# A change to a kernel

A Trainium2 kernel in raw Bass. Each change is traced through the code before it is run; then its result is given, and at the end why.

## The inputs

From the reference program:

~~~python
D_MODEL = 1024
BATCH = 1
SEQ = 256
DEPTH = 2
N_META = 16
N_HEADS = 16
N_KV_HEADS = 4
HEAD_DIM = 64
GROUP = N_HEADS // N_KV_HEADS
WINDOW = 128
BLOCK = 128
ATTN_SCALE = 1.0 / math.sqrt(HEAD_DIM)
Q_DIM = N_HEADS * HEAD_DIM
KV_DIM = N_KV_HEADS * HEAD_DIM
QKV_DIM = Q_DIM + 2 * KV_DIM
NEG_INF = -1e30
NUM_BUCKETS = 32
MAX_EXACT = NUM_BUCKETS // 2
MAX_DISTANCE = 128
RWKV_HEAD = 64
RWKV_HEADS = D_MODEL // RWKV_HEAD
D_DECAY_LORA = 64
D_AAA_LORA = 64
D_GATE_LORA = 160
GN_EPS = 64e-5
D_FF = int(round(8 * D_MODEL / 3 / 256)) * 256
N_EXPERTS = 8
TOP_K = 2
D_FF_EXPERT = 7 * D_MODEL // 2
ALPHA = (2 * DEPTH) ** 0.25
BETA = (8 * DEPTH) ** -0.25
LN_EPS = 1e-5
N_ATTN = (DEPTH + 1) // 2
N_RWKV = DEPTH // 2
kernel_name = "hybrid_swa_sink_rwkv7_moe_deepnorm"
~~~

The reference program's inputs, by name, type and shape:

~~~text
x: float32 [1, 256, 1024]
meta_tokens: float32 [16, 1024]
rel_bias: float32 [32, 16]
ln_mix_g: float32 [2, 1024]
ln_mix_b: float32 [2, 1024]
ln_ffn_g: float32 [2, 1024]
ln_ffn_b: float32 [2, 1024]
attn_w_qkv: float32 [1, 1024, 1536]
attn_b_qkv: float32 [1, 1536]
attn_sinks: float32 [1, 16]
attn_w_o: float32 [1, 1024, 1024]
rwkv_mu: float32 [1, 6, 1024]
rwkv_w0: float32 [1, 1024]
rwkv_w1: float32 [1, 1024, 64]
rwkv_w2: float32 [1, 64, 1024]
rwkv_a0: float32 [1, 1024]
rwkv_a1: float32 [1, 1024, 64]
rwkv_a2: float32 [1, 64, 1024]
rwkv_g1: float32 [1, 1024, 160]
rwkv_g2: float32 [1, 160, 1024]
rwkv_k_k: float32 [1, 1024]
rwkv_k_a: float32 [1, 1024]
rwkv_r_k: float32 [1, 16, 64]
rwkv_w_rkv: float32 [1, 3, 1024, 1024]
rwkv_lnx_g: float32 [1, 1024]
rwkv_lnx_b: float32 [1, 1024]
rwkv_w_o: float32 [1, 1024, 1024]
ffn_w_gu: float32 [1, 1024, 5632]
ffn_w_down: float32 [1, 2816, 1024]
moe_router: float32 [1, 1024, 8]
moe_w_gu: float32 [1, 8, 1024, 7168]
moe_w_down: float32 [1, 8, 3584, 1024]
~~~

## The kernel

This version passes the check below. Parts that the changes do not touch are left out, as marked.

~~~python
from contextlib import ExitStack
import numpy as np
import concourse.bass as bass
from concourse import mybir
from concourse.alu_op_type import AluOpType as ALU
F32, I32 = mybir.dt.float32, mybir.dt.int32
F32R = mybir.dt.float32r
ACT = mybir.ActivationFunctionType
AX = mybir.AxisListType
P = 128
D = 1024
KC = D // P
N_META, SEQ = 16, 256
T = N_META + SEQ
HEADS, KV_HEADS, HD = 16, 4, 64
WINDOW = 128
D_FF, D_FFE, EXPERTS = 2816, 3584, 8
FT, FTE = D_FF // P, D_FFE // P
ALPHA = 4 ** 0.25
# ... lines 20 to 22 left out
TILES = 16
# ... lines 24 to 27 left out
SL_RKV = SL_DN + FT * KC // TILES
SL_O2 = SL_RKV + 12
SL_MOE = SL_O2 + 4
# ... lines 31 to 43 left out
CH = 64
N_CH = 1 + SEQ // CH
START = [0] + [N_META + CH * i for i in range(SEQ // CH)]
TEXT = slice(N_META, T)
# ... lines 48 to 55 left out
def recurrence_order():
# ... lines 57 to 74 left out
    for c in range(N_CH):
# ... lines 76 to 79 left out
        if c + 1 < N_CH:
            ahead = [("first", c + 1)] + [("level", c + 1, i) for i in range(len(levels_of(c + 1)))]
# ... lines 82 to 92 left out
def tokens_of(c):
    return CH if c else N_META
# ... lines 95 to 101 left out
R_BANK = [0, 1, 2, 3, 2, 3, 0, 1]
GROUP = 512
GROUPS = D_FFE // GROUP
SL_GROUP = 4
CAP = 96
TOKENS = T - N_META
TT = TOKENS // P
# ... lines 109 to 115 stand in the diff
def gn_out(k):
    return GN_ROOT + (2 * k + 3 if k < KC - 1 else 2 * KC)
LN_READY = 10
FRONT = 6
ARENA = 28800
SPARE = 2432
SL_YN, SL_SCATTER, SL_ADDED = 1, (1, 3), (3, 5)
SL_SLOTS, SL_PUT = 0, 1
EARLY = 2
MASKS = ["low2", "low2T", "upper_eq", "upper"] + [f"off{b}" for b in LEVELS] + ["eye64"]
def build(nc, A, OUT):
    ctx = ExitStack()
    with ctx:
        def sb(name, shape, dtype=F32):
            return ctx.enter_context(nc.sbuf_tensor(name, shape, dtype))
        def sem(name):
            return ctx.enter_context(nc.semaphore(name))
        ring = sb("ring", [P, SLOTS, TILES * P])
        h = sb("h", [P, KC, T])
        with nc.sbuf_tensor("z", [P, KC, T], F32) as z, nc.sbuf_tensor("sq", [P, KC, T], F32) as sq:
# ... lines 136 to 138 left out
        eye = sb("eye", [P, P])
# ... lines 140 to 145 left out
        with nc.sbuf_tensor("arena", [P, ARENA], F32) as arena, nc.sbuf_tensor("spare", [P, SPARE], F32) as spare:
            pass
        def rounded(name, start, shape):
            with ExitStack() as place:
                if start:
                    place.enter_context(nc.sbuf_tensor(f"before_{name}", [P, start], F32R))
                return place.enter_context(nc.sbuf_tensor(name, shape, F32R))
        PS = ctx.enter_context(nc.psum_tensor("PS", [P, 8, 512], F32))
# ... lines 154 to 242 left out
        hn_hi = rounded("hn_hi", 0, [P, TT, D])
        hn_lo = rounded("hn_lo", TT * D, [P, TT, D])
# ... lines 245 to 249 left out
        put = sb("put", [P, EXPERTS, TOKENS], F32R)
        gates_hl = sb("gates_split", [P, TT, 2, EXPERTS], F32R)
        ones = sb("ones", [P, P])
        taken = [0]
        def next_of(*shape):
            taken[0] += int(np.prod(shape))
            return carve(taken[0] - int(np.prod(shape)), *shape, memory=experts)
# ... lines 257 to 262 stand in the diff
        cmp_b = next_of(TT, EXPERTS, EXPERTS)
        before = next_of(EXPERTS, EXPERTS)
        sel = next_of(TT, EXPERTS)
        ex = next_of(TT, EXPERTS)
        top = next_of(TT)
        gates = next_of(TT, EXPERTS)
        place = next_of(TT, EXPERTS)
        slot_gate = next_of(EXPERTS)
        most = next_of(1)
        places = next_of(PASSES * CAP + P)
        numbers = places[:, 0:PASSES * CAP]
        tri = places[:, PASSES * CAP:PASSES * CAP + P]
        sq_flat = sq_r[:, :, :].rearrange("p k t -> p (k t)")
        pick = sq_flat[:, 0:TT * EXPERTS * CAP].rearrange("p (t e c) -> p t e c", t=TT, e=EXPERTS)
# ... lines 277 to 289 left out
        hn_ps, hn_hi_set, hn_split = sem("tokens_T_in_psum"), sem("tokens_T_rounded"), sem("tokens_T_split")
# ... lines 291 to 297 left out
        s_router = sem("router_loaded")
# ... lines 299 to 310 left out
        zsum = [sem(f"residual{i}_added") for i in range(4)]
# ... lines 312 to 314 left out
        ln_act = [sem(f"ln{i}_scalar_steps") for i in range(4)]
# ... lines 316 to 327 left out
        rt_pe, rt_dve, rt_act = sem("router_products"), sem("router_vector_steps"), sem("router_scalar_steps")
        picked = sem("picks_built")
# ... lines 330 to 336 left out
        def _(sp):
# ... lines 338 to 340 left out
            for j in range(SLOTS):
# ... lines 342 to 344 left out
                sp.dma_start(ring[:, j, :], A["slabs"][j, :, :]).then_inc(loaded[j], 16)
# ... lines 346 to 351 left out
            for n in range(N_SLABS // SLOTS * SLOTS, N_SLABS):
                sp.wait_ge(slab_taken, n - SLOTS + 1)
                sp.dma_start(ring[:, n % SLOTS, :], A["slabs"][n, :, :]).then_inc(loaded[n % SLOTS], 16)
            sp.wait_ge(rt_dve, RT_FLAG)
# ... lines 356 to 364 left out
            for k in range(0, KC, 2):
                sp.wait_ge(ln_act[3], LN_READY + k + 1)
                sp.dma_start(OUT[:, k:k + 2, :], h[:, k:k + 2, N_META:T]).then_inc(s_out, 16)
            sp.wait_ge(s_out, 16 * KC // 2)
        @block.gpsimd
        def _(pool):
            pool.dma_start(bv[0:1, :], A["b_v"]).then_inc(s_bv, 16)
            pool.dma_start(sinks[:, :], A["sinks"].broadcast_to([P, HEADS])).then_inc(s_sinks, 16)
            pool.dma_start(vec[:, :], A["vecs"]).then_inc(s_early, 16)
            pool.dma_start(eye[:, :], A["squares"][:, 0:P]).then_inc(s_early, 16)
# ... lines 375 to 380 left out
            for t, (q0, qn, kn) in enumerate(Q_TILES):
                at = 1
                for s, k0, k1 in KEYS[t]:
                    src = bass.AP(tensor=scratch.tensor, offset=s * LINE + T - q0 - qn + k0,
                                  ap=[[1, qn], [2 * LINE, HEADS], [1, k1 - k0]])
                    pool.dma_start(bias_of(t)[0:qn, :, at:at + k1 - k0], src).then_inc(s_bias[t], 16)
                    at = at + k1 - k0
            pool.wait_ge(qkv_kept, KEPT_V)
            for tile, row, source, first, n in V_ROWS:
                rows = v_tail if source == 4 else vn[:, source, :]
                pool.dma_start(vn[row:row + n, tile, :], rows[first:first + n, :]).then_inc(s_vrows, 16)
# ... lines 392 to 411 left out
            def sum_front(l):
                cols = columns_of(l)
                pool.wait_ge(zsum[l], 2)
                pool.tensor_tensor(out=sq[:, KC - 1, cols], in0=z[:, 0, cols], in1=z[:, 1, cols], op=ALU.add)\
                    .then_inc(z_front[l], 1)
                for m in range(2, FRONT):
                    pool.wait_ge(zsum[l], m + 1)
# ... lines 419 to 431 left out
            for part, c, *level in order:
# ... lines 433 to 436 left out
                if part == "first":
                    for g in range(2):
                        at = (slice(None), slice(4 * g, 4 * g + 4), slice(0, n))
# ... lines 440 to 442 left out
                    for g in range(2):
                        at = (slice(None), slice(4 * g, 4 * g + 4), slice(0, n))
# ... lines 445 to 447 left out
                elif part == "level":
                    for g in range(2):
                        at = (slice(None), slice(4 * g, 4 * g + 4), slice(0, n))
                        if len(levels_done) >= 2:
                            pool.wait_ge(c_pe, PT[("u", *levels_done[-2], g)])
                        pool.tensor_tensor(out=otm[len(levels_done) % 2][at], in0=ltm[q][at],
                                           in1=mask(f"off{LEVELS[level[0]]}"), op=ALU.mult).then_inc(c_pool, 1)
                    levels_done.append((c, level[0]))
                elif part == "x" and c:
                    at = (slice(None), slice(None), slice(START[c], START[c] + n))
                    pool.tensor_tensor(out=z[at], in0=r_[at], in1=k_[at], op=ALU.mult).then_inc(rk_steps, 1)
                    pool.wait_ge(rk_steps, c)
                    pool.tensor_tensor(out=z[at], in0=z[at], in1=v_all("r_k", n), op=ALU.mult).then_inc(rk_set, 1)
# ... lines 461 to 465 left out
            pool.wait_ge(slab_used, SL_MOE)
            pool.dma_start(router[:, :, :], A["router"]).then_inc(s_router, 16)
            pool.dma_start(before[:, :, :], A["before"]).then_inc(s_router, 16)
            pool.dma_start(places, A["places"][:, 0:PASSES * CAP + P]).then_inc(s_router, 16)
            pool.dma_start(ones[:, :], A["places"][:, PASSES * CAP + P:]).then_inc(s_router, 16)
        @block.tensor
        def _(pe):
# ... lines 473 to 501 left out
            def layer_norm(l):
                cols = columns_of(l)
                if l < 3:
# ... lines 505 to 508 left out
                    for k in range(FRONT, KC):
                        pe.wait_ge(zsum[l], k + 1)
                        mm = pe.matmul(PS[:, 0, cols], ones_d[:, :], z[:, k, cols], start=False, stop=k == KC - 1)
                    mm.then_inc(ln_pe[l], 1)
                for k in range(KC):
                    pe.wait_ge(ln_act[l], k + 1)
# ... lines 515 to 564 left out
            def transposes(u):
# ... lines 566 to 570 left out
                for p in range(2):
                    for i, (_, n) in enumerate(parts):
                        at = qn * (len(parts) * p + i)
# ... lines 574 to 645 left out
            for i, (name, m) in enumerate(ITEMS):
                at = slice(P * m, P * (m + 1))
# ... lines 648 to 677 left out
            for i in range(3):
                for n in range(SL_RKV + 4 * i, SL_RKV + 4 * (i + 1)):
                    base = SL_RKV + 4 * i
# ... lines 681 to 704 left out
            def group_norm():
                pe.wait_ge(c_dve, len(DV))
                for m in range(KC):
                    pe.wait_ge(c_act, AV["y", N_CH - 1, 0, m // 4])
                    pe.matmul(PS[:, m, TEXT], mean_head[:, :], r_[:, m, TEXT], start=True, stop=True).then_inc(gn_pe, 1)
# ... lines 710 to 717 left out
            def per_head(g, b, n_out, width, *pairs, col=0):
                for m in range(4 * g, 4 * g + 4):
                    at = col + CH * (m - 4 * g)
# ... lines 721 to 756 left out
            for part, c, *level in order:
# ... lines 758 to 819 left out
                elif part[:-1] == "bonus":
# ... lines 821 to 827 left out
                    for m in range(4):
                        mm = pe.matmul(PS[:, m, TEXT], same_head[:, :], z[:, 4 * i + m, TEXT], start=True, stop=True)
                    mm.then_inc(c_pe, 1)
                else:
                    for g in range(2):
                        per_head(g, 6, 64, CH, (by_token(bnat[q], c, CH), by_token(sam, c, CH)),
                                 (by_token(knat[q], c, CH), by_token(vnat[q], c, CH)))
            group_norm()
            pe.wait_ge(gn_dve, gn_scaled(1))
# ... lines 837 to 873 stand in the diff
                            mm = pe.matmul(PS[:, 2 * (j % 4) + i, 0:HALF], rows[:, t, P * k:P * k + P],
                                           pick[:, t, 4 * half:4 * half + 4, :].rearrange("p e c -> p (e c)"),
                                           start=t == 0, stop=t == TT - 1)
                        mm.then_inc(done, 1)
            def gates_of_slots(o):
                pe.wait_ge(rt_dve, RT_GATES)
                for e in range(EXPERTS):
                    for t in range(TT):
                        mm = pe.matmul(PS[0:CAP, 4, 2 * EXPERTS * e:2 * EXPERTS * (e + 1)], pick[:, t, e, :],
                                       gates_hl[:, t, :, :].rearrange("p i e -> p (i e)"), start=t == 0, stop=t == TT - 1)
                mm.then_inc(slots_ps, 1)
            def slots_to_tokens(o):
                pe.wait_ge(slots_kept, o + 1)
                for e in range(EXPERTS):
                    for t in range(TT):
                        mm = pe.transpose(PS[0:CAP, 4 + e // 2, TOKENS * (e % 2) + P * t:TOKENS * (e % 2) + P * (t + 1)],
                                          pick[:, t, e, :].bitcast(F32), eye[:, :])
                mm.then_inc(put_ps, 1)
            def scatter(q, e, part):
# ... lines 893 to 896 left out
                elif part:
                    pe.wait_ge(zsum[3], 4 * q + 3)
                for m in range(4 * part, 4 * part + 4):
                    out = PS[:, bank + m % 4 // 2, TOKENS * (m % 2):TOKENS * (m % 2 + 1)]
# ... lines 901 to 903 left out
            def products_by_half(n, b, pieces):
                w = lambda x, c: x[:, b, GROUP * c:GROUP * (c + 1)]
                pe.wait_ge(hi_set, n + 1)
                for half in range(2):
# ... lines 908 to 916 left out
                    mm.then_inc(slab_used if half else out_half, 1)
            def sums_of_last_norm(added):
                for k in range(KC):
                    pe.wait_ge(zsum[3], added + k // 2 + 1)
                    mm = pe.matmul(PS[:, 0, TEXT], ones_d[:, :], z[:, k, TEXT], start=k == 0, stop=k == KC - 1)
                return mm
            def expert(o, q, e):
                def hidden_transposed(g):
# ... lines 925 to 927 left out
                    elif g == 0 and e:
                        pe.wait_ge(zsum[3], 4 * q + 1)
# ... lines 930 to 938 left out
                for i in range(SL_EXPERT):
                    g, part = i // SL_GROUP, i % SL_GROUP
                    at = slice(CAP * e, CAP * (e + 1))
# ... lines 942 to 957 left out
                    if e == EXPERTS - 1 and i == SL_EXPERT - 1:
                        products_by_half(SL_EXPERT * q + (SL_MOE + i), (SL_MOE + i) % 2, pieces)
                    else:
                        products(SL_EXPERT * q + (SL_MOE + i), (SL_MOE + i) % 2, GROUP, pieces, tokens_stay=True)
# ... lines 962 to 968 left out
                    if i >= 5 and (i - 5) % SL_GROUP == 0 and (i - 5) // SL_GROUP < GROUPS:
                        hidden_transposed((i - 5) // SL_GROUP)
            gather(0)
            for e in range(EXPERTS):
                expert(0, e, e)
            scatter(EXPERTS - 1, EXPERTS - 1, 0)
            scatter(EXPERTS - 1, EXPERTS - 1, 1)
# ... lines 976 to 982 stand in the diff
                        expert(i, EXPERTS * i + e, e)
                    scatter(EXPERTS * i + (EXPERTS - 1), EXPERTS - 1, 0)
                    scatter(EXPERTS * i + (EXPERTS - 1), EXPERTS - 1, 1)
                sums_of_last_norm(4 * EXPERTS * PASSES - 3).then_inc(summed_again, 1)
            layer_norm(3)
        @block.scalar
        def _(act):
            def round_slab(n):
# ... lines 991 to 994 left out
                act.activation(w_hi[:, n % 2, :], ring[:, n % SLOTS, :], ACT.Copy).then_inc(hi_set, 1)
            def round_quarter(n, i):
# ... lines 997 to 1000 left out
                act.activation(quarter(w_hi[:, n % 2, :], i), quarter(ring[:, n % SLOTS, :], i), ACT.Copy)\
                   .then_inc(hi_set if i == 3 else part_hi, 1)
            def layer_norm(l):
                cols = columns_of(l)
                for k in range(KC):
                    act.wait_ge(ln_dve[l], k + 1)
                    act.activation(sq[:, k, cols], z[:, k, cols], ACT.Square).then_inc(ln_act[l], 1)
                act.wait_ge(ln_dve[l], 9)
                act.activation(rstd[:, cols], rstd[:, cols], ACT.Sqrt).then_inc(ln_act[l], 1)
# ... lines 1010 to 1014 left out
                for k in range(KC):
                    act.wait_ge(ln_dve[l], 11 + k)
                    act.activation(h[:, k, cols], z[:, k, cols], ACT.Identity, bias=v_of(f"b{l}", k))\
                       .then_inc(ln_act[l], 1)
            act.wait_ge(s_h0, 16)
            for k in range(KC):
                act.activation(sq_r[:, k, :], h[:, k, :], ACT.Copy).then_inc(h_hi_set, 1)
# ... lines 1022 to 1030 left out
            act.activation(kx_last[:, :, 0:17], kx[:, :, 0:17], ACT.Copy).then_inc(qkv_kept, 1)
            act.activation(kx_last[:, :, 17:KN_MAX], kx[:, :, 65:T + 1], ACT.Copy).then_inc(qkv_kept, 1)
# ... lines 1033 to 1050 left out
            def keep_out(w):
# ... lines 1052 to 1054 left out
                act.activation(o_hi[:, m:m + 2, q0:q0 + qn],
                               PS[:, 4 + w % 2, 0:2 * qn].rearrange("p (m q) -> p m q", m=2), ACT.Copy).then_inc(o_kept, 1)
# ... lines 1057 to 1085 left out
            def round_hidden(f):
                act.wait_ge(gu_free, f + 3)
                act.activation(dh_hi[:, f, :], dh[:, f % 2, :], ACT.Copy).then_inc(dense_hi, 1)
# ... lines 1089 to 1100 left out
            def round_mix(i, ks):
                for k in ks:
                    act.wait_ge(mixed, 24 + 8 * i + k + 1)
                    act.activation(mix_hi[i][:, k, :], mix[i][:, k, :], ACT.Copy).then_inc(mix_hi_set, 1)
# ... lines 1105 to 1109 left out
            act.activation(hidden[64:128, 0, :], PS[64:128, 4, 0:T], ACT.Copy).then_inc(l1_kept, 1)
# ... lines 1111 to 1118 left out
            for j in range(12):
# ... lines 1120 to 1122 left out
                if j < 8:
                    act.wait_ge(slab_used, n + 1)
                    for m in (2 * j % 8, 2 * j % 8 + 1):
                        act.activation((v_, k_)[j // 4][:, m, :], PS[:, m, 0:T], ACT.Copy).then_inc(rkv_kept, 1)
                if j in (0, 1):
                    round_mix(1, range(4 * j, 4 * j + 4))
                if j == 4:
                    act.wait_ge(pre_dve, PRE["scan1"])
                    act.activation(e1[:, :, :], cum[:, :, :], ACT.Exp, scale=-DECAY).then_inc(pre_act, 1)
                if j in (5, 6):
                    round_mix(2, range(4 * (j - 5), 4 * (j - 5) + 4))
                if j == 5:
                    act.wait_ge(pre_act, PRE_A["e1"])
                    act.activation(em[:, :, :], cum[:, :, :], ACT.Exp, scale=DECAY).then_inc(pre_act, 1)
# ... lines 1137 to 1155 left out
            for part, c, *level in order:
                n, q = tokens_of(c), c % 2
                i = level[0] if level else 0
                at = {"x": 4, "sa": 6, "y": 4, "level": 0, "first": 2}.get(part)
# ... lines 1160 to 1165 left out
                for g in range(2):
                    heads = slice(4 * g, 4 * g + 4)
                    act.wait_ge(c_pe, PT[name, c, i, g])
                    rows = PS[:, at + g, 0:256].rearrange("p (m t) -> p m t", m=4)
                    if part == "first":
# ... lines 1171 to 1177 left out
                    act.activation(out, rows, ACT.Copy).then_inc(c_act, 1)
                    kept = kept + 1
                if part == "level" and c == N_CH - 1 and i >= 2:
                    act.wait_ge(c_pe, PT["s", N_CH - 2, 0, 1])
                    for j in ((), (), (0, 1), (2,), (3,))[i]:
                        round_quarter(SL_O2, j)
            assert kept == len(AV)
            for m in range(KC):
                act.wait_ge(gn_dve, GN_NORMED + m)
                act.activation(sq[:, m, TEXT], r_[:, m, TEXT], ACT.Square).then_inc(gn_act, 1)
            act.wait_ge(gn_dve, GN_SUM)
            act.activation(rstd[0:HEADS, TEXT], rstd[0:HEADS, TEXT], ACT.Sqrt).then_inc(gn_act, 1)
            round_slab(SL_O2 + 1)
# ... lines 1191 to 1197 stand in the diff
                for t in range(TT):
                    act.wait_ge(hn_ps, TT * o + (t + 1))
                    act.activation(hn_hi[:, t, :].rearrange("p (b c) -> p b c", b=2), PS[:, 2 * t:2 * t + 2, :],
                                   ACT.Copy).then_inc(hn_hi_set, 1)
            def keep_gathered(o):
                for j in range(JOBS):
                    half, k = divmod(j, KC)
                    act.wait_ge(x_hi_ps, JOBS * o + (j + 1))
                    act.activation(x_hi[:, k, HALF * half:HALF * (half + 1)], PS[:, 2 * (j % 4), 0:HALF],
                                   ACT.Copy).then_inc(x_hi_kept, 1)
            def round_expert_slab(q, i):
                n = SL_MOE + i
                act.wait_ge(loaded[n % SLOTS], 96 * q + 16 * (n // SLOTS + 1))
                act.wait_ge(hi_free, SL_EXPERT * q + (n - 1))
                act.wait_ge(slab_taken, SL_EXPERT * q + (n - 1))
                act.activation(w_hi[:, n % 2, :], ring[:, n % SLOTS, :], ACT.Copy).then_inc(hi_set, 1)
            def expert(o, q, e):
                for i in range(SL_EXPERT):
                    if e or i >= EARLY:
                        round_expert_slab(q, i)
                    if e and i == SL_YN:
                        round_out(q - 1, e - 1)
                    if i % SL_GROUP == 3 and i // SL_GROUP < GROUPS:
                        g = i // SL_GROUP
                        act.wait_ge(slab_used, SL_EXPERT * q + (SL_MOE + SL_GROUP * g + 2))
# ... lines 1223 to 1225 left out
                    if e == 0 and i == SL_PUT + 2:
                        act.wait_ge(put_ps, o + 1)
                        for c in range(2):
                            act.activation(put[0:CAP, 4 * c:4 * c + 4, :].rearrange("p (b e) t -> p b (e t)", b=2),
                                           PS[0:CAP, 4 + 2 * c:6 + 2 * c, :], ACT.Copy).then_inc(put_kept, 1)
                    if i % SL_GROUP == 3 and 1 <= i // SL_GROUP <= GROUPS:
                        g = i // SL_GROUP - 1
                        act.wait_ge(hidT_ps, GROUPS * q + (g + 1))
                        act.activation(hid_hi[:, 4 * g:4 * g + 4, :].rearrange("p k c -> p (k c)"),
                                       PS[:, 4 + g % 2, 0:4 * CAP], ACT.Copy).then_inc(hid_hi_set, 1)
            def round_out(q, e, o=None):
                for i in range(2):
                    if i == 0 and o is not None:
                        act.wait_ge(out_half, o + 1)
                    else:
# ... lines 1241 to 1249 stand in the diff
            act.activation(sge[:, 0:1], ex[:, 0, 0:1], ACT.Sigmoid)
            keep_gathered(0)
            for e in range(EXPERTS):
                expert(0, e, e)
            round_out(EXPERTS - 1, EXPERTS - 1, 0)
            act.wait_ge(rt_dve, RT_FLAG)
            with act.If(act.value_load(flag[0:1, 0:1]) > 0):
                with act.Fori(1, PASSES) as i:
                    for j in range(EARLY):
                        round_expert_slab(EXPERTS * i, j)
# ... lines 1260 to 1266 left out
        def _(dve):
            class Steps:
                def __init__(self, s, n=0):
                    self.s, self.n = s, n
                def step(self, ins):
                    self.n = self.n + 1
                    ins.then_inc(self.s, 1)
                    dve.wait_ge(self.s, self.n)
                def mark(self, ins):
                    self.n = self.n + 1
                    ins.then_inc(self.s, 1)
            tt = lambda o, a, b, op=ALU.mult: dve.tensor_tensor(out=o, in0=a, in1=b, op=op)
            def split_slab(n):
# ... lines 1280 to 1282 left out
                tt(w_lo[:, n % 2, :], ring[:, n % SLOTS, :], w_hi[:, n % 2, :].bitcast(F32), ALU.subtract)\
                    .then_inc(slab_taken, 1)
            def left(lo, x, hi, wait, value, done):
                dve.wait_ge(wait, value)
                tt(lo, x, hi.bitcast(F32), ALU.subtract).then_inc(done, 1)
            def residual(l, base, chunks, cols=slice(0, T)):
                slabs = KC * chunks // TILES
                for n in range(slabs):
                    dve.wait_ge(slab_used, base + n + 1)
                    for m in range(KC):
# ... lines 1293 to 1299 stand in the diff
                dve.wait_ge(ln_pe[l], 1)
                dve.wait_ge(zsum[l], 8 if l < 3 else 4 * EXPERTS + 1)
                cols = columns_of(l)
                for k in range(KC):
                    s.mark(dve.tensor_tensor(out=z[:, k, cols], in0=z[:, k, cols], in1=PS[:, 0, cols], op=ALU.subtract))
                dve.wait_ge(ln_pe[l], 2)
                s.mark(dve.tensor_scalar(rstd[:, cols], PS[:, 1, cols], LN_EPS, None, ALU.add))
                dve.wait_ge(ln_act[l], 9)
                s.step(dve.reciprocal(rstd[:, cols], rstd[:, cols]))
                for k in range(KC):
                    s.mark(dve.scalar_tensor_tensor(out=z[:, k, cols], in0=z[:, k, cols], scalar=v_of(f"g{l}", k),
                                                    in1=rstd[:, cols], op0=ALU.mult, op1=ALU.mult))
# ... lines 1312 to 1316 left out
            def split_normed(k):
                dve.wait_ge(h_hi_set, KC + k + 1)
                dve.wait_ge(ln_dve[0], 11 + k)
                dve.scalar_tensor_tensor(out=h_lo[:, k, :], in0=z[:, k, :], scalar=v_of("b0", k),
                                         in1=h_hi[:, k, :].bitcast(F32), op0=ALU.add, op1=ALU.subtract).then_inc(h_split, 1)
# ... lines 1322 to 1348 left out
            for t, (q0, qn, kn) in enumerate(Q_TILES):
                dve.tensor_copy(bias_of(t)[0:qn, :, 0:1], sinks[0:qn, :].unsqueeze(2)).then_inc(s_sink_cols, 1)
# ... lines 1351 to 1376 left out
            for f in range(FT):
# ... lines 1378 to 1381 left out
                tt(gu[:, :], sg[:, :], PS[:, 2 * (f % 2), 0:T]).then_inc(dense_gate, 1)
                dve.wait_ge(dense_gate, f + 1)
                tt(dh[:, f % 2, :], gu[:, :], PS[:, 2 * (f % 2) + 1, 0:T]).then_inc(gu_free, 1)
# ... lines 1385 to 1387 left out
            dve.wait_ge(ln_act[0], LN_READY + 7)
# ... lines 1389 to 1391 left out
            def shift(k):
                dve.wait_ge(ln_act[1], LN_READY + k)
                tt(z[:, k, 1:T], h[:, k, 0:T - 1], h[:, k, 1:T], ALU.subtract)
                s.mark(dve.tensor_scalar(z[:, k, 0:1], h[:, k, 0:1], -1.0, None, ALU.mult))
            def mixture(out, name, k):
                dve.scalar_tensor_tensor(out=out[:, k, :], in0=z[:, k, :], scalar=v_of(name, k),
                                         in1=h[:, k, :], op0=ALU.mult, op1=ALU.add).then_inc(mixed, 1)
# ... lines 1399 to 1430 left out
            def keep_r(m):
                dve.wait_ge(pre_act, PRE_A["e1"])
                dve.memset(r_[:, m, 0:N_META], 0.0)
                tt(r_[:, m, TEXT], PS[:, R_BANK[m], TEXT], e1[:, m, TEXT]).then_inc(r_kept, 1)
# ... lines 1435 to 1508 left out
            def step(ins):
                ins.then_inc(c_dve, 1)
                steps.append(ins)
# ... lines 1512 to 1517 left out
            for part, c, *level in order:
# ... lines 1519 to 1523 left out
                def one(g, product, out, a, b=None, op=ALU.mult, width=n):
                    def half(x):
# ... lines 1526 to 1532 left out
                if part == "first":
                    at = MASKS.index("upper_eq")
# ... lines 1535 to 1576 left out
            gn.mark(dve.reciprocal(rstd[0:HEADS, TEXT], rstd[0:HEADS, TEXT]))
            def scale(k):
                dve.wait_ge(gn_pool, k + 1)
                dve.wait_ge(gn_pe, KC + 2 + k)
                gn.mark(dve.scalar_tensor_tensor(out=r_[:, k, TEXT], in0=gated_y[:, k, TEXT], scalar=v_of("lnx_g", k),
                                                 in1=PS[:, k, TEXT], op0=ALU.mult, op1=ALU.mult))
                assert gn.n == gn_scaled(k)
            def split_output(k):
                dve.wait_ge(gn_dve, gn_out(k))
                left(out_lo[:, k, TEXT], r_[:, k, TEXT], out_hi[:, k, TEXT], out_hi_set, k + 1, out_split)
            scale(0)
            for k in range(KC):
                if k + 1 < KC:
                    scale(k + 1)
                dve.wait_ge(gn_dve, gn_scaled(k))
                gn.mark(tt(r_[:, k, TEXT], r_[:, k, TEXT], z[:, k, TEXT], ALU.add))
                assert gn.n == gn_out(k)
                if k:
                    split_output(k - 1)
            split_output(KC - 1)
            split_slab(SL_O2 + 1)
            residual(2, SL_O2, KC, TEXT)
            layer_norm(2)
            def split_expert_slab(q, i):
                n = SL_MOE + i
                dve.wait_ge(hi_set, SL_EXPERT * q + (n + 1))
# ... lines 1603 to 1614 stand in the diff
            s.step(tt(cmp_b[:, :, :, :], other, own, ALU.is_equal))
            s.step(tt(cmp_b[:, :, :, :], cmp_b[:, :, :, :], before[:, :, :].unsqueeze(1).broadcast_to(four)))
            s.step(tt(cmp_a[:, :, :, :], other, own, ALU.is_gt))
            s.step(tt(cmp_a[:, :, :, :], cmp_a[:, :, :, :], cmp_b[:, :, :, :], ALU.add))
            s.step(dve.tensor_reduce(out=sel[:, :, :], in_=cmp_a[:, :, :, :], axis=AX.X, op=ALU.add))
            s.step(dve.tensor_scalar(sel[:, :, :], sel[:, :, :], 2.0, None, ALU.is_lt))
            assert s.n == RT_SEL
            two = [P, TT, EXPERTS]
# ... lines 1623 to 1655 stand in the diff
            s.step(dve.reciprocal(top[:, :], top[:, :]))
            s.step(tt(gates[:, :, :], gates[:, :, :], top[:, :].unsqueeze(2).broadcast_to(two)))
            s.step(dve.tensor_copy(gates_hl[:, :, 0, :], gates[:, :, :]))
            s.step(tt(gates_hl[:, :, 1, :], gates[:, :, :], gates_hl[:, :, 0, :].bitcast(F32), ALU.subtract))
            assert s.n == RT_GATES
            def keep_slot_gates(o):
                dve.wait_ge(slots_ps, o + 1)
                at = 2 * EXPERTS + 1
                dve.tensor_copy(slot_gate[0:CAP, :], PS[0:CAP, 4, 0:at * EXPERTS - EXPERTS:at]).then_inc(pads, 1)
                dve.wait_ge(pads, o + 1)
                tt(slot_gate[0:CAP, :], slot_gate[0:CAP, :], PS[0:CAP, 4, EXPERTS:at * EXPERTS:at], ALU.add)\
                    .then_inc(slots_kept, 1)
            def split_out(q, e):
                for i in range(2):
                    at = slice(GROUP * i, GROUP * (i + 1))
                    dve.wait_ge(yn_rounded, 2 * q + (i + 1))
                    dve.scalar_tensor_tensor(out=yn_lo[0:CAP, at], in0=PS[0:CAP, 6 + i, :], scalar=slot_gate[0:CAP, e:e + 1],
                                             in1=yn_hi[0:CAP, at].bitcast(F32), op0=ALU.mult, op1=ALU.subtract)\
                       .then_inc(yn_split, 1)
            def add_out(q, part, bank=4):
                dve.wait_ge(scattered, 2 * q + (part + 1))
                for i in range(2):
                    m = 4 * part + 2 * i
                    at = z[:, m:m + 2, N_META:T]
                    tt(at, at, PS[:, bank + i, :].rearrange("p (m t) -> p m t", m=2), ALU.add).then_inc(zsum[3], 1)
            def expert(o, q, e):
                for i in range(SL_EXPERT):
                    if e or i >= EARLY:
                        split_expert_slab(q, i)
# ... lines 1685 to 1691 left out
                    if i % SL_GROUP == 0 and 0 <= g < GROUPS:
                        dve.wait_ge(gated, GROUPS * q + (g + 1))
                        tt(gue[0:CAP, :], sge[0:CAP, :], PS[0:CAP, 2 * (g % 2), :]).then_inc(gate_used, 1)
                    if i % SL_GROUP == 1 and 0 <= g < GROUPS:
                        dve.wait_ge(gate_used, GROUPS * q + (g + 1))
                        dve.wait_ge(slab_used, SL_EXPERT * q + (SL_MOE + SL_GROUP * g + 4))
                        tt(hid_rows[0:CAP, g % 2, :], gue[0:CAP, :], PS[0:CAP, 2 * (g % 2) + 1, :])\
                            .then_inc(rows_set, 1)
                    if i % SL_GROUP == 3 and 0 <= g < GROUPS:
                        dve.wait_ge(hid_hi_set, GROUPS * q + (g + 1))
                        tt(hid_lo[:, 4 * g:4 * g + 4, :].rearrange("p k c -> p (k c)"), PS[:, 4 + g % 2, 0:4 * CAP],
# ... lines 1703 to 1709 stand in the diff
            add_out(EXPERTS - 1, 0)
            add_out(EXPERTS - 1, 1, 6)
            with dve.If(dve.value_load(flag[0:1, 0:1]) > 0):
# ... lines 1713 to 1720 stand in the diff
                    split_out(EXPERTS * i + (EXPERTS - 1), EXPERTS - 1)
                    add_out(EXPERTS * i + (EXPERTS - 1), 0)
                    add_out(EXPERTS * i + (EXPERTS - 1), 1, 6)
                dve.wait_ge(summed_again, 1)
                dve.wait_ge(zsum[3], 4 * EXPERTS * PASSES + 1)
            layer_norm(3)
def slabs_of(tiles):
# ... lines 1728 to 1743 left out
def constants():
# ... lines 1745 to 1752 left out
    eye = np.eye(P, dtype=np.float32)
# ... lines 1754 to 1761 left out
    before = np.broadcast_to((np.arange(8)[None, :] < np.arange(8)[:, None]).astype(np.float32), (P, 8, 8))
# ... lines 1763 to 1821 left out
~~~

## The check

Each version is built for the chip and then run in the instruction-level simulator with its race detector on. The run must end, and the outputs must be finite and agree with the reference within bounds. A version can fail by a data race, a semaphore race, a deadlock, NaN or inf, wrong values, a read of memory that it has not written, or a refusal by the build. The simulator fills memory that was never written with NaN and refuses most reads of bytes that still belong to an earlier tile.

## Change 1, to the kernel above

~~~diff
--- before.py
+++ after.py
@@ -109,7 +109,7 @@
 PASSES = -(-TOKENS // CAP)
 HALF = EXPERTS // 2 * CAP
 JOBS = 2 * KC
-RT_SEL, RT_EXP, RT_POS, RT_FLAG, RT_GATES = 7, 9, 10, 12, 18
+RT_LOGITS, RT_SEL, RT_EXP, RT_POS, RT_FLAG, RT_GATES = 1, 8, 10, 11, 13, 19
 GN_NORMED, GN_SUM, GN_ROOT = 9, 17, 18
 def gn_scaled(k):
     return GN_ROOT + (1 if k == 0 else 2 * k)
@@ -257,6 +257,7 @@
         sge = next_of(GROUP)
         gue = next_of(GROUP)
         hid_rows = next_of(2, GROUP)
+        logits_T = hid_rows[0:EXPERTS, 0, 0:TOKENS]
         router = next_of(KC, EXPERTS)
         lg = next_of(TT, EXPERTS)
         cmp_a = next_of(TT, EXPERTS, EXPERTS)
@@ -837,37 +838,46 @@
             linear(SL_O2, 8, KC, lambda k: out_hi[:, k, TEXT], lambda k: out_lo[:, k, TEXT], (out_split, lambda k: k + 1),
                    cols=TEXT)
             layer_norm(2)
-            pe.wait_ge(ln_act[2], LN_READY + 7)
-            pe.wait_ge(s_router, 64)
             def tokens_at(t):
                 return slice(N_META + P * t, N_META + P * (t + 1))
+            def tokens_to_rows(t, ks=range(KC)):
+                for k in ks:
+                    mm = pe.transpose(PS[:, 2 * t + k // 4, P * (k % 4):P * (k % 4) + P],
+                                      h[:, k, tokens_at(t)], eye[:, :])
+                    if k == KC - 1:
+                        mm.then_inc(hn_ps, 1)
+            pe.wait_ge(s_router, 64)
+            for k in range(KC):
+                pe.wait_ge(ln_act[2], LN_READY + k)
+                mm = pe.matmul(PS[0:EXPERTS, 6, TEXT], router[:, k, :], h[:, k, TEXT], start=k == 0, stop=k == KC - 1)
+            mm.then_inc(rt_pe, 1)
+            tokens_to_rows(0, range(3))
+            pe.wait_ge(rt_dve, RT_LOGITS)
             for t in range(TT):
-                for k in range(KC):
-                    mm = pe.matmul(PS[:, 6, EXPERTS * t:EXPERTS * (t + 1)], h[:, k, tokens_at(t)],
-                                   router[:, k, :], start=k == 0, stop=k == KC - 1)
+                mm = pe.transpose(PS[:, 6, EXPERTS * t:EXPERTS * (t + 1)], logits_T[:, P * t:P * (t + 1)],
+                                  eye[0:EXPERTS, 0:EXPERTS])
             mm.then_inc(rt_pe, 1)
-            def tokens_to_rows():
-                for t in range(TT):
-                    for k in range(KC):
-                        mm = pe.transpose(PS[:, 2 * t + k // 4, P * (k % 4):P * (k % 4) + P],
-                                          h[:, k, tokens_at(t)], eye[:, :])
-                    mm.then_inc(hn_ps, 1)
-            tokens_to_rows()
+            tokens_to_rows(0, range(3, KC))
+            tokens_to_rows(1)
             pe.wait_ge(rt_dve, RT_SEL)
             for t in range(TT):
                 for i in range(t + 1):
-                    pe.matmul(PS[:, 7, EXPERTS * t:EXPERTS * (t + 1)], ones[:, :] if i < t else tri[:, :],
-                              sel[:, i, :], start=i == 0, stop=i == t)
+                    mm = pe.matmul(PS[:, 7, EXPERTS * t:EXPERTS * (t + 1)], ones[:, :] if i < t else tri[:, :],
+                                   sel[:, i, :], start=i == 0, stop=i == t)
+            mm.then_inc(rt_pe, 1)
             for t in range(TT):
                 mm = pe.matmul(PS[0:1, 7, 32:32 + EXPERTS], ones[:, 0:1], sel[:, t, :], start=t == 0, stop=t == TT - 1)
             mm.then_inc(rt_pe, 1)
             def gather(o):
-                pe.wait_ge(hn_split, TT * o + TT)
+                pe.wait_ge(hn_hi_set, TT * o + TT)
+                pe.wait_ge(hn_split, TT * o + 1)
                 for j in range(JOBS):
                     half, k = divmod(j, KC)
                     if k == 0:
                         pe.wait_ge(picked, 2 * o + (half + 1))
                     for i, (rows, kept, done) in enumerate(((hn_hi, x_hi_kept, x_hi_ps), (hn_lo, x_lo_kept, x_lo_ps))):
+                        if j == 0 and i:
+                            pe.wait_ge(hn_split, TT * o + TT)
                         if j >= 4:
                             pe.wait_ge(kept, JOBS * o + (j - 3))
                         for t in range(TT):
@@ -976,7 +986,8 @@
             sums_of_last_norm(4 * EXPERTS - 3).then_inc(ln_pe[3], 1)
             with pe.If(pe.value_load(flag[0:1, 0:1]) > 0):
                 with pe.Fori(1, PASSES) as i:
-                    tokens_to_rows()
+                    tokens_to_rows(0)
+                    tokens_to_rows(1)
                     pe.wait_ge(zsum[3], 4 * EXPERTS * i + 1)
                     gather(i)
                     for e in range(EXPERTS):
@@ -1191,7 +1202,7 @@
             for k in range(KC):
                 act.wait_ge(gn_dve, gn_out(k))
                 act.activation(out_hi[:, k, TEXT], r_[:, k, TEXT], ACT.Copy).then_inc(out_hi_set, 1)
-            for n in range(SL_O2 + 2, SL_MOE):
+            for n in range(SL_O2 + 2, SL_MOE + EARLY):
                 round_slab(n)
             layer_norm(2)
             def round_rows(o):
@@ -1241,9 +1252,8 @@
                         act.wait_ge(slab_used, SL_EXPERT * q + (SL_MOE + SL_EXPERT))
                     act.activation(yn_hi[0:CAP, GROUP * i:GROUP * (i + 1)], PS[0:CAP, 6 + i, :], ACT.Copy,
                                    scale=slot_gate[0:CAP, e:e + 1]).then_inc(yn_rounded, 1)
-            for i in range(EARLY):
-                round_expert_slab(0, i)
             round_rows(0)
+            act.activation(z[:, :, TEXT], h[:, :, TEXT], ACT.Copy, scale=ALPHA).then_inc(zsum[3], 1)
             act.wait_ge(rt_dve, RT_EXP)
             act.activation(ex[:, :, :], ex[:, :, :], ACT.Exp).then_inc(rt_act, 1)
             act.wait_ge(rt_act, 1)
@@ -1293,7 +1303,7 @@
                         if (chunks * (m + 1) - 1) // TILES == n:
                             dve.scalar_tensor_tensor(out=z[:, m, cols], in0=h[:, m, cols], scalar=ALPHA, in1=PS[:, m, cols],
                                                      op0=ALU.mult, op1=ALU.add).then_inc(zsum[l], 1)
-                    if base + n + 2 < SL_MOE and n < slabs - 1:
+                    if base + n + 2 <= SL_MOE and n < slabs - 1:
                         split_slab(base + n + 2)
             def layer_norm(l):
                 s = Steps(ln_dve[l])
@@ -1603,12 +1613,12 @@
                 dve.wait_ge(slab_used, SL_EXPERT * q + (n - 1))
                 tt(w_lo[:, n % 2, :], ring[:, n % SLOTS, :], w_hi[:, n % 2, :].bitcast(F32), ALU.subtract)\
                     .then_inc(slab_taken, 1)
-            for i in range(EARLY):
-                split_expert_slab(0, i)
-            dve.wait_ge(ln_act[2], LN_READY + 7)
             dve.wait_ge(s_router, 64)
             dve.wait_ge(rt_pe, 1)
             s = Steps(rt_dve)
+            s.mark(dve.tensor_copy(logits_T, PS[0:EXPERTS, 6, TEXT]))
+            assert s.n == RT_LOGITS
+            dve.wait_ge(rt_pe, 2)
             s.step(dve.tensor_copy(lg[:, :, :], PS[:, 6, 0:TT * EXPERTS].rearrange("p (t e) -> p t e", t=TT)))
             four = [P, TT, EXPERTS, EXPERTS]
             other, own = lg[:, :, :].unsqueeze(2).broadcast_to(four), lg[:, :, :].unsqueeze(3).broadcast_to(four)
@@ -1623,33 +1633,34 @@
             s.step(dve.tensor_reduce(out=top[:, :], in_=lg[:, :, :], axis=AX.X, op=ALU.max))
             s.step(tt(ex[:, :, :], lg[:, :, :], top[:, :].unsqueeze(2).broadcast_to(two), ALU.subtract))
             assert s.n == RT_EXP
-            def split_rows(o):
-                for t in range(TT):
-                    dve.wait_ge(hn_hi_set, TT * o + (t + 1))
-                    two_banks = lambda x: x.rearrange("p (b c) -> p b c", b=2)
-                    tt(two_banks(hn_lo[:, t, :]), PS[:, 2 * t:2 * t + 2, :], two_banks(hn_hi[:, t, :]).bitcast(F32),
-                       ALU.subtract).then_inc(hn_split, 1)
-            def build_picks(first):
+            def split_rows(o, t):
+                dve.wait_ge(hn_hi_set, TT * o + (t + 1))
+                two_banks = lambda x: x.rearrange("p (b c) -> p b c", b=2)
+                tt(two_banks(hn_lo[:, t, :]), PS[:, 2 * t:2 * t + 2, :], two_banks(hn_hi[:, t, :]).bitcast(F32),
+                   ALU.subtract).then_inc(hn_split, 1)
+            def build_picks(first, half):
                 four = [P, TT, EXPERTS // 2, CAP]
-                for half in range(2):
-                    at = slice(4 * half, 4 * half + 4)
-                    tt(pick[:, :, at, :], first.unsqueeze(1).unsqueeze(1).broadcast_to(four),
-                       place[:, :, at].unsqueeze(3).broadcast_to(four), ALU.is_equal).then_inc(picked, 1)
+                at = slice(4 * half, 4 * half + 4)
+                tt(pick[:, :, at, :], first.unsqueeze(1).unsqueeze(1).broadcast_to(four),
+                   place[:, :, at].unsqueeze(3).broadcast_to(four), ALU.is_equal).then_inc(picked, 1)
             def keep_gathered(o):
                 for j in range(JOBS):
                     half, k = divmod(j, KC)
                     dve.wait_ge(x_lo_ps, JOBS * o + (j + 1))
                     dve.tensor_copy(x_lo[:, k, HALF * half:HALF * (half + 1)], PS[:, 2 * (j % 4) + 1, 0:HALF])\
                         .then_inc(x_lo_kept, 1)
-            split_rows(0)
-            dve.wait_ge(rt_pe, 2)
+            split_rows(0, 0)
+            dve.wait_ge(rt_pe, 3)
             s.step(dve.scalar_tensor_tensor(out=place[:, :, :], in0=PS[:, 7, 0:TT * EXPERTS].rearrange("p (t e) -> p t e", t=TT),
                                             scalar=1.0, in1=sel[:, :, :], op0=ALU.add, op1=ALU.mult))
             assert s.n == RT_POS
+            build_picks(numbers[:, 0:CAP], 0)
+            split_rows(0, 1)
+            dve.wait_ge(rt_pe, 4)
             s.step(dve.tensor_reduce(out=most[0:1, :], in_=PS[0:1, 7, 32:32 + EXPERTS], axis=AX.X, op=ALU.max))
             s.step(dve.tensor_scalar(flag[0:1, :], most[0:1, :], CAP + 1.0, None, ALU.is_ge))
             assert s.n == RT_FLAG
-            build_picks(numbers[:, 0:CAP])
+            build_picks(numbers[:, 0:CAP], 1)
             dve.wait_ge(rt_act, 1)
             s.step(tt(gates[:, :, :], ex[:, :, :], sel[:, :, :]))
             s.step(dve.tensor_reduce(out=top[:, :], in_=gates[:, :, :], axis=AX.X, op=ALU.add))
@@ -1703,7 +1714,8 @@
                            hid_hi[:, 4 * g:4 * g + 4, :].rearrange("p k c -> p (k c)").bitcast(F32), ALU.subtract)\
                             .then_inc(hid_split, 1)
             keep_gathered(0)
-            dve.tensor_scalar(z[:, :, N_META:T], h[:, :, N_META:T], ALPHA, None, ALU.mult).then_inc(zsum[3], 1)
+            split_expert_slab(0, 1)
+            dve.wait_ge(zsum[3], 1)
             for e in range(EXPERTS):
                 expert(0, e, e)
             split_out(EXPERTS - 1, EXPERTS - 1)
@@ -1713,8 +1725,10 @@
                 with dve.Fori(1, PASSES) as i:
                     for j in range(EARLY):
                         split_expert_slab(EXPERTS * i, j)
-                    split_rows(i)
-                    build_picks(numbers[:, bass.ds(CAP * i, CAP)])
+                    split_rows(i, 0)
+                    split_rows(i, 1)
+                    build_picks(numbers[:, bass.ds(CAP * i, CAP)], 0)
+                    build_picks(numbers[:, bass.ds(CAP * i, CAP)], 1)
                     keep_gathered(i)
                     for e in range(EXPERTS):
                         expert(i, EXPERTS * i + e, e)
~~~

### Trace

1. Hunks in order.
 - RT constants gain `RT_LOGITS = 1`; the later ones rise by one.
 - `logits_T` becomes a view of `hid_rows[0:8, 0, 0:256]`.
 - PE: the router product is transposed into PS bank 6, partitions 0:8, columns 16:272, then turned back into bank 6 columns 0:16. `tokens_to_rows` is split. `rt_pe` now reaches 4. `gather` waits on `hn_hi_set` and `hn_split` in pieces.
 - PE loop: two calls of `tokens_to_rows`.
 - ACT: `round_slab` runs to `SL_MOE + EARLY` before norm 2; z = ALPHA·h moves to ACT with `zsum[3]`.
 - DVE: `residual` splits one more slab; the early expert splits go; the logits are copied; `split_rows` and `build_picks` are cut into parts and interleaved with the `place` and `most` steps.
 - DVE: `split_expert_slab(0, 1)` and a wait on `zsum[3]` replace the ALPHA product; the loop calls follow the new signatures.

2. Step counts. `s.mark` logits 1; lg 2; is_equal 3, product 4, is_gt 5, add 6, reduce 7, is_lt 8 = RT_SEL. Max 9, subtract 10 = RT_EXP. Place 11 = RT_POS; most 12; flag 13 = RT_FLAG. Then gates product, sum, reciprocal, product, copy, subtract: 14 to 19 = RT_GATES. All asserts hold.

3. `logits_T`: the DVE copy writes 8 partitions × 256 floats after `dve.wait_ge(rt_pe, 1)`. PE reads them after `pe.wait_ge(rt_dve, RT_LOGITS)`. The transpose takes [8,128] with `eye[0:8, 0:8]` to [128,8], which is legal. The later expert writes to `hid_rows` come after `dve.wait_ge(rt_pe, 2)`. Within bank 6 PE writes columns 0:16 only after the DVE read of 16:272 has finished. The DVE read of 0:16 waits for 2. Closed.

4. Removed DVE wait on `ln_act[2]` 17: the PE router loop waits `LN_READY + k` up to 17 before `rt_pe` 1, so it is implied. Transposes into banks 0 and 1 follow 17 too, after the norm's DVE reads of those banks.

5. Does the early rounding deadlock? `SL_MOE = SL_O2 + 4`. `residual(2)` splits SL_O2+2 at n=0, SL_O2+3 at n=1, SL_MOE at n=2, and nothing at n=3. ACT rounds SL_O2+2 up to SL_MOE+1 in order. By the waits of `round_expert_slab`, SL_MOE needs SL_O2+2 split and its high products done, which precedes `slab_used` SL_O2+3, the wait DVE passes at n=2. SL_MOE+1 needs SL_O2+3 split, done at n=1. No cycle appears; the waits inside `round_slab` and `split_slab` are left out. `split_expert_slab(0, 1)` waits `hi_set` SL_MOE+2 and `slab_used` SL_MOE, both met by then. The gather in front of it needs no slab.

6. z on ACT: does `act.activation(z[:, :, TEXT], h[:, :, TEXT], ...)` read h too soon after ACT's own writes? `round_rows(0)` before it waits `hn_ps` 2, and PE raised that only after `ln_act[2]` 17. So the h writes and the z reads are complete. The DVE writes to z came before through `ln_dve[2]`. DVE waits `zsum[3]` 1 before any `add_out`, so the counter has ordered increments: ACT's 1, then DVE's. Closed.

7. `hn_ps`: `tokens_to_rows(0, range(3))` never meets k=7, so it adds nothing; `range(3, 8)` gives 1 and t=1 gives 2. ACT and DVE read banks 0,1 in turn through `hn_hi_set` 1, then 2,3 through 2. Closed.

8. Bank 7, first look. PE raises `rt_pe` to 3 after the position products (columns 0:16), then at once issues `PS[0:1, 7, 32:32 + EXPERTS]`. DVE waits 3 and reads `PS[:, 7, 0:TT * EXPERTS]`. Does anything hold the count products back? No PE wait stands between them. The Trainium skill's PSUM page says that a TensorE write and a VectorE read in one bank and quadrant at once collide even at disjoint columns. Quadrant 0 is shared, so these two are unordered. Before the change, one increment after the counts covered both.

9. Bank 7, second look: who next writes the count columns? `gather(0)` sends job j, piece i to `PS[:, 2 * (j % 4) + i, 0:HALF]`, HALF = 4·96 = 384. j=0: banks 0,1. j=1: 2,3. j=2: 4,5. j=3: 6,7. So j=3, i=1 writes bank 7 columns 0:384 on all partitions, over partition 0 columns 32:40.
 The PE waits met by then: `hn_hi_set` 2, `hn_split` 1, `picked` 1 at j=0, and `hn_split` 2 at j=0, i=1. `if j >= 4` gives no wait on j=1 to 3, and `k == 0` comes again only at j=8.
 DVE order: place; `build_picks(..., 0)` (`picked` 1); `split_rows(0, 1)` (`hn_split` 2); `dve.wait_ge(rt_pe, 4)`; then `most` reads `PS[0:1, 7, 32:32 + EXPERTS]`.

10. Does one of those waits cover the `most` read? `picked` 1 and `hn_split` 2 both fire before that read is issued. `rt_pe` orders PE before DVE, the wrong direction. `rt_dve` is not waited on again by PE ahead of the gather; its last wait is RT_SEL = 8, and `most` is step 12. In the old order `split_rows(0)` and `most` both preceded `build_picks`, so `picked` 1 covered the read. Now nothing does: a write and a read of the same bytes stand unordered.

11. Other gather banks. Bank 0 at j=0, i=0: both ACT reads are done by `hn_hi_set` 2, and the DVE read of t=0 by `hn_split` 1. Bank 1 is covered by the same. Banks 2,3 at j=1: `hn_split` 2. Bank 6: the lg read precedes RT_SEL. The `place` read of bank 7 is followed by `picked` 1 only after its own `s.step` wait, so it is ordered against the gather. Second half: j=8 waits `picked` 2, after the flag. These close.

12. Loop passes: `split_rows(i, 0)`, `split_rows(i, 1)` and two `build_picks` add 2 to each of `hn_split` and `picked`, matching `TT * o` and `2 * o`. No `most` read stands there.

13. Weighing. The `most` read against gather j=3 is unordered on overlapping bytes; the count write against the `place` read is unordered within one bank and quadrant. In time PE may well come late for the first, leaving the values right, but an order check does not rely on that. Deadlock, space and legality show no fault. The forecast is a data race in PSUM bank 7.

Verdict before the run: it fails with a data race (chance of passing: 10 in 100).

### Result

The version failed with a data race.

~~~text
PsumBankConflict: PSUM bank conflict (core 0): DVE READ(PS) and the earlier PE WRITE(PS) both use PSUM bank 7, partitions 0-31, and nothing orders them: the earlier instruction is PE instruction #5224 and engine DVE is only synchronized with PE instructions through #5222.
Prior Instruction I-5459 :  PE Matmult out=[dt.float32@PS_set+3616:[[4096, 1], [1, 8]]] in=[dt.float32@experts_set+2456:[[2944, 128], [1, 8]], dt.float32@ones_set:[[128, 128], [1, 1]]] start_tensor_calc=False stop_tensor_calc=True tile_size=(128, 32) tile_position=(0, 0)  update:S[router_products]++1
Current Instruction I-24380 : DVE TensorScalarPtr wait:S[router_products]>=3 out=[dt.float32@experts_set+2498:[[2944, 128], [1, 16]]] in=[dt.float32@PS_set+3584:[[4096, 128], [1, 16]], 1, dt.float32@experts_set+2448:[[2944, 128], [1, 16]]] op0=AluOpType.add reverse0=False op1=AluOpType.mult reverse1=False apply_transpose=False is_tensor_scalar_addr=False is_scalar_tensor_tensor=True is_tensor_tensor_scan=False negate_second_output=False  update:S[router_vector_steps]++1
~~~

## Trying a fix

Step 8 found it: PE #5224 is the last count product at PS+3616, bank 7 column 32; #5222 carries `router_products` 3, all that DVE's 16-column read at PS+3584 waits for. Steps 9 and 10 name the second gap, `most` against gather job 3, which is mended too.

~~~diff
--- before.py
+++ after.py
@@ -867,5 +867,5 @@
             mm.then_inc(rt_pe, 1)
             for t in range(TT):
-                mm = pe.matmul(PS[0:1, 7, 32:32 + EXPERTS], ones[:, 0:1], sel[:, t, :], start=t == 0, stop=t == TT - 1)
+                mm = pe.matmul(PS[0:1, 6, 32:32 + EXPERTS], ones[:, 0:1], sel[:, t, :], start=t == 0, stop=t == TT - 1)
             mm.then_inc(rt_pe, 1)
             def gather(o):
@@ -876,4 +876,6 @@
                     if k == 0:
                         pe.wait_ge(picked, 2 * o + (half + 1))
+                    if j == 3:
+                        pe.wait_ge(rt_dve, RT_FLAG)
                     for i, (rows, kept, done) in enumerate(((hn_hi, x_hi_kept, x_hi_ps), (hn_lo, x_lo_kept, x_lo_ps))):
                         if j == 0 and i:
@@ -1658,5 +1660,5 @@
             split_rows(0, 1)
             dve.wait_ge(rt_pe, 4)
-            s.step(dve.tensor_reduce(out=most[0:1, :], in_=PS[0:1, 7, 32:32 + EXPERTS], axis=AX.X, op=ALU.max))
+            s.step(dve.tensor_reduce(out=most[0:1, :], in_=PS[0:1, 6, 32:32 + EXPERTS], axis=AX.X, op=ALU.max))
             s.step(dve.tensor_scalar(flag[0:1, :], most[0:1, :], CAP + 1.0, None, ALU.is_ge))
             assert s.n == RT_FLAG
~~~

Bank 6 is free for the counts: both its reads precede RT_SEL, which PE awaits. The `place` read then has bank 7 to itself, and `picked` 1 orders it before the gather. Job 3 now waits for RT_FLAG, after the `most` read; DVE reaches that step without any gather result, so no cycle arises. In later passes the wait is already met. A hidden fault in the early slab rounding, whose waits are partly left out, remains the main risk. Chance of passing: 84 in 100.

The patched version passed the check.

The run confirms that the patch passes; the patched version was not run on a chip. It cures both faults: the counts leave the bank that `place` reads, and gather job 3 waits for `most`. The price is that job 3 can no longer run ahead of `RT_FLAG`, which is one step past the `most` read. No run tested the `j == 3` wait alone. The count products may still overlap the `place` step.

## Why change 1 failed

The rule is that two engines' accesses to one PSUM bank and quadrant need an order even at disjoint columns. In the passing kernel the position and count products shared one increment, which DVE awaited as `rt_pe` 2.

For the second gap, a write has to wait for the last read of the bytes it replaces. `most` used to stand before `build_picks`, so `picked` 1 covered it.

On a chip, accesses that overlap in time could give the reader wrong data.

The trace in hindsight. The forecast was right, and step 8 decided it: it named the pair that the message names, with the shared bank and quadrant and the missing wait.

Step 5 rests partly on the left-out waits of `round_slab` and `split_slab`. In step 13, "PE may well come late" is a guess about timing.

Steps 9 and 10 found a second fault by reading alone. The failing run stopped before it, so no message confirms it; the patched version closes it with the wait at `j == 3`.

To carry over. When one semaphore increment after a run of PSUM writes is split in two, check whether the products now behind the first increment still write a bank and quadrant that the released reader is reading, disjoint columns included. Where a read is moved behind a signal, check which later writer relied on that signal.
